# A change to a kernel

A Trainium2 kernel in raw Bass. Each change is traced through the code before it is run; then its result is given, and at the end why.

## The inputs

From the reference program:

~~~python
D_MODEL = 1024
BATCH = 1
SEQ = 256
DEPTH = 2
D_FF = 2816
NORM_EPS = 1e-6
LRU_WIDTH = 512
LRU_HEADS = 8
LRU_HEAD_DIM = LRU_WIDTH // LRU_HEADS
LRU_CONV_WIDTH = 4
LRU_C = 8.0
MLA_HEADS = 8
QK_NOPE_DIM = 64
QK_ROPE_DIM = 32
V_HEAD_DIM = 64
Q_LORA_RANK = 384
KV_LORA_RANK = 256
ROPE_THETA = 10000.0
Q_BLOCK = 128
CONV_CH = 512
CONV_WIDTH = 31
N_BRANCH = 3
IN_A = 2 * LRU_WIDTH
IN_B = Q_LORA_RANK + KV_LORA_RANK + QK_ROPE_DIM
IN_C = 2 * CONV_CH
IN_G = N_BRANCH * D_MODEL
D_IN = IN_A + IN_B + IN_C + IN_G
MAX_POS_OFFSET = 4096
N_HEADS = 16
HEAD_DIM = 64
ATTN_WIDTH = N_HEADS * HEAD_DIM
DILATED_PATTERNS = ((128, 1), (512, 4), (2048, 16))
N_GROUPS = len(DILATED_PATTERNS)
FOX_Q_BLOCK = 128
ROT_DIM = HEAD_DIM // 4
ROPE_THETA_2 = 500000.0
D_FF_2 = -(-8 * D_MODEL // (3 * 256)) * 256
RMS_EPS = 1e-6
NEG_INF = -1e30
N_MIXERS = 2
N_A_LAYERS = (DEPTH + 1) // 2
N_B_LAYERS = DEPTH // 2
_drawn_inputs = setup_inputs
def setup_inputs(seed=0):
    out = dict(first_inputs(seed))
    for name, value in second_inputs(seed + 1).items():
        if name != "x":
            out[name + "_2"] = value
    return out
def setup_inputs(seed=0):
    import zlib
    import numpy as np
    out = dict(_drawn_inputs(seed))
    spreads = {}
    factors = {'ffn1_norm': 3.658,
     'mix_norm': 2.968,
     'lru_b_gate': 8.0,
     'q_norm': 8.0,
     'kv_norm': 8.0,
     'conv_ln_g': 3.847,
     'conv_ln_b': 3.898,
     'ffn2_norm': 4.258,
     'a_norm_2': 6.989,
     'b_norm_2': 6.551,
     'ffn_norm_2': 2.667,
     'final_norm_2': 2.667}
    for name, (base, spread) in spreads.items():
        noise = np.random.default_rng([zlib.crc32(name.encode()), seed]).standard_normal(out[name].shape)
        drawn = base * np.exp(spread * noise) if base else spread * noise
        out[name] = __import__('jax').numpy.asarray(drawn.astype(out[name].dtype))
    for name, factor in factors.items():
        out[name] = (out[name] * factor).astype(out[name].dtype)
    return out
~~~

## The kernel

This version passes the check below. Parts that the changes do not touch are left out, as marked.

~~~python
from contextlib import ExitStack
import numpy as np
import concourse.bass as bass
from concourse import mybir
F32, F32R, BF16, I32 = mybir.dt.float32, mybir.dt.float32r, mybir.dt.bfloat16, mybir.dt.int32
ACT, ALU = mybir.ActivationFunctionType, mybir.AluOpType
AX = mybir.AxisListType.X
P = 128
S, D, DEPTH = 256, 1024, 2
RB = S // P
KT = D // P
FF = 2816
UNITS = FF // 256
W = 512
# ... lines 15 to 18 left out
HD, NH, GROUPS, ROT = 64, 16, 3, 16
# ... lines 20 to 29 left out
DIL_TURNS = (NORM_TURNS + [(f"{qk}{half}.{g}.{b}", "act" if qk == "q" else "dve")
                           for half in range(2) for g in range(GROUPS) for qk in "qk" for b in range(2)]
# ... lines 32 to 40 left out
DIL_UNITS = ([(f"{t}{half}.{g}", 2, "dve" if t == "v" else "act") for half in range(2) for g in range(GROUPS) for t in "qkv"]
# ... lines 42 to 51 left out
    def upto(self, name, *kinds):
        return sum(self.kind[n] in kinds for n in self.names[:self.place(name) + 1])
# ... lines 54 to 57 left out
def turn_counts(turns):
    o = Order(turns)
    return {"turn": len(turns), "thi": o.total("split"), "tdve": o.total("split", "dve"), "tact": o.total("act")}
def unit_counts(units):
    o = Order(units)
    return {"unit": len(units), "udve": o.total("dve"), "uact": o.total("act"), "slot": sum(n for _, n, _ in units)}
# ... lines 64 to 70 left out
KEYS = ("slot", "turn", "thi", "tdve", "tact", "x", "norm", "gain", "ffn", "unit", "udve", "uact", "mix", "head")
LAYER = ("ffn", "mix", "ffn")
TAIL = ("fin", "dil", "ffn", "fox", "ffn", "fin")
class Base:
    def __init__(self, per_layer, const, layer, first=False, final=False, ffn_scale=1.0):
# ... lines 76 to 80 left out
        self.slot, self.unit, self.udve, self.uact = at("slot"), at("unit"), at("udve"), at("uact")
# ... lines 82 to 99 left out
        for (before, b), (p, after) in zip(phases, phases[1:]):
# ... lines 101 to 112 left out
for _n, _c in (("ident", P), ("invf", ROPE // 2), ("upper", P), ("mask_s", 2 * P), ("mask_d0", GROUPS * P),
               ("mask_d1", 2 * GROUPS * P), ("dcos", RB * ROT // 2), ("dsin", RB * ROT // 2)):
# ... lines 115 to 119 left out
def program(nc, w_stream, gains, vecs, gate_w, chunks, b_f, fins, consts, x_in, positions, out):
    ctx = ExitStack()
    with ctx:
        def sb(name, shape, dt=F32):
            return ctx.enter_context(nc.sbuf_tensor(name, shape, dt))
        def sem(name):
            return ctx.enter_context(nc.semaphore(name))
# ... lines 127 to 136 left out
        maskb = sb("maskb", [P, 2 * P + 3 * GROUPS * P], BF16)
# ... lines 138 to 143 left out
        psum = ctx.enter_context(nc.psum_tensor("psum", [P, 8, W], F32))
# ... lines 145 to 191 left out
        d_qT, d_kT = region(2048, GROUPS * 4, S), region(2048 + 3072, GROUPS * 4, S)
        d_v = region(8192, RB, GROUPS, W)
        d_p = [[region(11264 + 1152 * b + 384 * rb, (rb + 1) * GROUPS * P) for rb in range(RB)] for b in range(2)]
        d_pt = [region(at_, 3 * GROUPS * P) for at_ in (13568, 17280)]
        d_o = region(14720, RB, D)
        x_q, x_k = region(0, RB, NH, HD + 2), region(2112, RB, NH, HD + 2)
# ... lines 198 to 206 left out
        hi_done, lo_done, slot_used = sem("hi_done"), sem("lo_done"), sem("slot_used")
# ... lines 208 to 210 left out
        udve, uact = sem("unit_out_dve"), sem("unit_out_act")
# ... lines 212 to 216 left out
        s_in, max_done, exp_done, p_turned = sem("scores_in_psum"), sem("max_done"), sem("exp_done"), sem("p_turned")
# ... lines 218 to 234 left out
        bank = lambda b: psum[:, b]
        pair = lambda u: psum[:, 2 * (u % 2):2 * (u % 2) + 2]
        tbank = lambda t: psum[:, 6 + t % 2]
        def run_phases(eng, phase):
            with eng.Fori(0, DEPTH) as layer:
                for p, b in layer_phases(layer):
                    phase(p, b)
            for p, b in tail_phases:
                phase(p, b)
        def ring(b, i):
            return (b.ring + i) % 3
        def third(b, i):
            return b.third + (b.ring + i) // 3
        def product_in(eng, b, units, name):
            eng.wait_ge(slot_used, b.slot + units.slots_upto(name))
        def unit_products(eng, b, j):
            eng.wait_ge(slot_used, b.slot + (2 if isinstance(j, int) and j == 0 else j * 3 + 1))
        def gate_up(b, j):
            if isinstance(j, int) and j == 0:
                return pair(1 if b.final else 0)
            return psum[:, 4:6]
        def place(groups, bank0, h, rb):
            n = groups * (rb + 1) * P
            if groups == 1:
                return psum[:, bank0 + h % 2, rb * P:rb * P + n]
            if rb == 0:
                return psum[:, {4: 4, 6: 5}[bank0], 0:n]
            first_bank = {4: 2, 6: 6}[bank0]
            return psum[:, first_bank:first_bank + 2].rearrange("p a b -> p (a b)")[:, 0:n]
        def item(b, groups, h, rb):
            return (b.head + h) * 2 + (2 if groups == 1 else rb + 1)
        def signal(ins, what, groups, rb):
            if groups > 1:
                ins.then_inc(what, 1)
            elif rb == RB - 1:
                ins.then_inc(what, 2)
        def scores(groups, h, rb):
            return place(groups, 4, h, rb)
        def turned_p(groups, h, rb):
            return place(groups, 6, h, rb)
        def buffers(groups):
            return 2 if groups == 1 else 1
        def output_lag(groups):
            return 4 if groups == 1 else 2
        def o_banks(groups, round_):
            return psum[:, 2 - 2 * (round_ % 2):4 - 2 * (round_ % 2)] if groups == 1 else psum[:, 0:2]
        def over(ap, n):
            return ap.unsqueeze(1).to_broadcast([ap.shape[0], n, ap.shape[1]])
        @block.sync
        def _(sp):
            sp.dma_start(posi[:], positions).then_inc(pos_in, 16)
            sp.dma_start(con[:, 0:FIRST], consts[:, 0:FIRST]).then_inc(con_in, 16)
            sp.dma_start(x[:], x_in.rearrange("(r p) c -> p r c", p=P)).then_inc(x_loaded, 16)
            sp.dma_start(gain[:], gains[0]).then_inc(gain_in, 16)
            for s in range(3):
                sp.dma_start(raw[:, s], w_stream[s]).then_inc(loaded[s], 16)
            sp.dma_start(con[:, FIRST:], consts[:, FIRST:]).then_inc(rest_in, 16)
            sp.dma_start(bf_bc, b_f.partition_broadcast(P)).then_inc(rest_in, 16)
            def load(b, i, more=0):
                sp.wait_ge(lo_done, b.slot + more + (i + 1))
                src = w_stream[bass.ds(b.slot + more + (i + 3), 1)].rearrange("a p n -> (a p) n")
                sp.dma_start(raw[:, ring(b, i)], src).then_inc(loaded[ring(b, i)], 16)
            def next_gain(b):
                sp.wait_ge(tdve, b.tdve + 4)
                src = gains[bass.ds(b.gain + 1, 1)].rearrange("a p n -> (a p) n")
                sp.dma_start(gain[:], src).then_inc(gain_in, 16)
            def ffn(b):
                for i in range(8):
                    load(b, i)
                if not b.final:
# ... lines 305 to 310 left out
                with sp.Fori(0, UNITS - 4 if b.final else UNITS - 3) as j:
                    for i in range(8, 11):
                        load(b, i, more=j * 3)
# ... lines 314 to 342 left out
        def _(act):
            def split(b, i, more=0, thirds=0):
                r = ring(b, i + 2)
                act.wait_ge(loaded[r], (third(b, i + 2) + thirds) * 16 + 16)
                if not (i == 0 and isinstance(more, int)):
                    act.wait_ge(slot_used, b.slot + more + i)
                act.activation(whi[:, r], raw[:, r], ACT.Copy).then_inc(hi_done, 1)
            def norm_hi(b, half):
                if half == 0:
                    act.wait_ge(gain_in, b.gain * 16 + 16)
                for n in (2 * half, 2 * half + 1):
                    act.wait_ge(turned, b.turn + n + 1)
                    for i in range(2):
                        ins = act.activation(xTh[:, 2 * n + i], tbank(n)[:, i * S:(i + 1) * S], ACT.Copy,
                                             scale=gain[:, 2 * n + i:2 * n + i + 1])
# ... lines 358 to 363 left out
            def hi_turns(b, plan, name, dst, gains_=None):
# ... lines 365 to 369 left out
                else:
                    for i in range(tiles):
                        ins = act.activation(dst[:, i], src[:, i * S:(i + 1) * S], ACT.Copy, scale=gains_[i])
                    ins.then_inc(thi, 1)
            def attention(b, heads, h0, groups, p_rows, p_cols):
                lag = buffers(groups)
                def turned_out(h):
                    act.wait_ge(p_turned, item(b, groups, h, 0))
                    if h >= h0 + 2:
                        act.wait_ge(pv_done, item(b, groups, h - 2, 0))
                    if groups == 1:
                        act.activation(p_cols[h % 2], psum[:, 6 + h % 2, 0:3 * P], ACT.Copy).then_inc(pt_act, 1)
                    else:
                        act.activation(p_cols[h % 2][:, 0:groups * P], turned_p(groups, h, 0), ACT.Copy).then_inc(pt_act, 1)
                for h in range(h0, h0 + heads):
                    for rb in range(RB):
                        act.wait_ge(max_done, item(b, groups, h, rb))
                        if h >= h0 + 2:
                            act.wait_ge(p_turned, item(b, groups, h - 2, rb))
                        signal(act.activation(p_rows[h % 2][rb], scores(groups, h, rb), ACT.Exp, bias=negmax[:, 2 * h + rb:2 * h + rb + 1],
                                              accum_out=den[:, rb * NH + h:rb * NH + h + 1]), exp_done, groups, rb)
                        if rb == (0 if groups > 1 else 1) and h >= h0 + lag:
                            turned_out(h - lag)
                for h in range(h0 + heads - lag, h0 + heads):
                    turned_out(h)
            def unit_wait(b, plan, name):
                product_in(act, b, plan, name)
            def ffn(b):
# ... lines 398 to 403 left out
                def silu(j):
                    unit_products(act, b, j)
                    for rb in range(RB):
                        act.activation(f_sg[:, rb], gate_up(b, j)[:, rb, 0:256], ACT.Silu, scale=rs[:, rb:rb + 1]).then_inc(silu_done, 1)
                def h_hi(j):
                    for rb in range(RB):
                        act.wait_ge(turned, b.turn + j * 2 + (5 + rb))
                        act.activation(braT[:, 0, 0:2, rb * P:(rb + 1) * P], psum[:, 6 + rb, 0:256].rearrange("p (t s) -> p t s", s=P),
                                       ACT.Copy).then_inc(thi, 1)
                def unit(j, ahead=3):
                    split(b, -1, more=j * 3, thirds=j)
                    h_hi(j - 1)
                    split(b, 0, more=j * 3, thirds=j)
                    silu(j)
                    if ahead == 3:
                        split(b, 1, more=j * 3, thirds=j)
# ... lines 420 to 432 left out
            def mix(b):
                plan, units, M = Order(MIX_TURNS), Order(MIX_UNITS), b.mix
                done = [0]
                def upto(i):
                    while done[0] <= i:
                        split(b, done[0])
                        done[0] += 1
# ... lines 440 to 445 left out
                act.activation(lt[:, 4:8], lt[:, 0:4], ACT.Exp, scale=-1.0).then_inc(lam_act, 1)
                upto(1)
                act.wait_ge(r_done, b.norm + 1)
                def rows(name, dst, scale):
                    unit_wait(b, units, name)
                    for rb in range(RB):
                        n = int(np.prod(dst[rb].shape[1:]))
                        src = pair(units.place(name))[:, rb, 0:n]
                        if len(dst[rb].shape) == 3:
                            src = src.rearrange("p (h d) -> p h d", d=dst[rb].shape[2])
                        ins = act.activation(dst[rb], src, ACT.Copy, scale=scale[:, rb:rb + 1])
                    ins.then_inc(uact, 1)
# ... lines 458 to 464 left out
                def gates(n):
                    act.wait_ge(gates_in, M * 2 + n + 1)
                    dst, name = ((gr, "bgr"), (gi, "bgi"))[n]
                    for t in range(4):
                        ins = act.activation(dst[:, t], psum[:, 4 + t // 2, (t % 2) * S:(t % 2 + 1) * S], ACT.Sigmoid, bias=vec_(name, t))
# ... lines 470 to 498 left out
                for t in range(4):
                    act.activation(ltmp[:, t], gr[:, t], ACT.Exp, scale=lexp[:, t:t + 1])
                for t in range(4):
                    ins = act.activation(gr[:, t], gr[:, t], ACT.Tanh, scale=lsc[:, t:t + 1])
# ... lines 503 to 532 left out
                attention(b, MH, 0, 1, pm, ptm)
# ... lines 534 to 549 left out
                for t in range(4):
                    ins = act.activation(cacc[:, t], cacc[:, t], ACT.Silu, bias=vec_("lnb", t), scale=vec_("lng", t))
# ... lines 552 to 566 left out
            def dil(b):
                plan, units = Order(DIL_TURNS), Order(DIL_UNITS)
                done = [0]
                def upto(i):
                    while done[0] <= i:
                        split(b, done[0])
                        done[0] += 1
# ... lines 574 to 580 left out
                for half in range(2):
# ... lines 582 to 587 left out
                    def row(g, t):
                        n, u = "qk".index(t), units.place(f"{t}{half}.{g}")
                        unit_wait(b, units, f"{t}{half}.{g}")
                        m = half * GROUPS + g - 1
                        if m >= 0:
                            act.wait_ge(turned, b.turn + plan.place(f"{t}{m // GROUPS}.{m % GROUPS}.1") + 1)
                        for rb in range(RB):
                            ins = act.activation(d_stage[:, n, rb], pair(u)[:, rb], ACT.Copy, scale=(rs8 if t == "q" else rs)[:, rb:rb + 1])
                        ins.then_inc(uact, 1)
                    for g in range(GROUPS):
                        s0 = 6 * (half * GROUPS + g)
                        upto(s0 + 1)
                        row(g, "q")
                        upto(s0 + 3)
                        row(g, "k")
                        upto(s0 + 4)
                        q_out(g)
                        upto(s0 + 5)
                    attention(b, 8, 8 * half, GROUPS, d_p, d_pt)
# ... lines 607 to 610 left out
            def fox(b):
# ... lines 612 to 614 left out
                def upto(i):
                    while done[0] <= i:
                        split(b, done[0])
                        done[0] += 1
# ... lines 619 to 625 left out
                act.activation(x_lf[:, 1], x_lf[:, 0], ACT.Exp, scale=-1.0).then_inc(fox_act, 1)
                upto(2)
                def heads_out(t, dst, half):
                    for n in range(4 * half, 4 * half + 4, 2):
                        act.wait_ge(turned, b.turn + plan.place(f"{t}{n}") + 1)
                        act.activation(dst[0:HD + 2, 2 * n:2 * n + 2], tbank(plan.place(f"{t}{n}"))[0:HD + 2].rearrange("p (t s) -> p t s", s=S),
                                       ACT.Copy).then_inc(tact, 1)
                for t, row, dst, scale in (("q", x_q, x_qT, rs8), ("k", x_k, x_kT, rs)):
                    for n in range(2):
                        u = units.place(f"{t}{n}")
                        unit_wait(b, units, f"{t}{n}")
                        for rb in range(RB):
                            ins = act.activation(row[:, rb, 8 * n:8 * n + 8, 0:HD], pair(u)[:, rb].rearrange("p (h d) -> p h d", d=HD),
                                                 ACT.Copy, scale=scale[:, rb:rb + 1])
                        ins.then_inc(uact, 1)
                        if t == "q" and n == 0:
                            act.wait_ge(fox_pe, 1)
                            c = psum[:, 4, 0:RB * NH].rearrange("p (r h) -> p r h", r=RB)
                            act.activation(x_q[:, :, :, HD + 1], c, ACT.Copy)
                            act.activation(x_k[:, :, :, HD], c, ACT.Copy, scale=-1.0).then_inc(fox_act, 1)
# ... lines 646 to 649 left out
                attention(b, NH, 0, 1, x_p, x_pt)
# ... lines 651 to 663 left out
        def _(dve):
            TS, TT, STT = dve.tensor_scalar, dve.tensor_tensor, dve.scalar_tensor_tensor
            def split(b, i, more=0):
                r = ring(b, i + 2)
                dve.wait_ge(hi_done, b.slot + more + (i + 3))
# ... lines 669 to 707 left out
            def residual(u0, scale, ready, quarters):
                for c, rb in quarters:
                    ready(c, rb)
                    xs = x[:, rb, c * W:(c + 1) * W]
                    STT(xs, pair(u0 + c)[:, rb], scale, xs, ALU.mult, ALU.add).then_inc(x_done, 1)
            def next_norm(b):
                if b.next:
                    norm_lo(b.next, 0)
            def attention(b, heads, h0, groups, p_cols, o_rows, more=lambda h: None):
                lag = buffers(groups)
                def turned_out(h):
                    if groups == 1:
                        return
                    dve.wait_ge(p_turned, item(b, groups, h, 1))
                    if h >= h0 + 2:
                        dve.wait_ge(pv_done, item(b, groups, h - 2, 1))
                    dve.tensor_copy(p_cols[h % 2][:, groups * P:], turned_p(groups, h, 1)).then_inc(pt_dve, 1)
                def o_out(h):
                    dve.wait_ge(exp_done, (b.head + h) * 2 + 2)
                    for rb in range(RB):
                        dve.reciprocal(rden[:, rb * NH + h - 7:rb * NH + h + 1], den[:, rb * NH + h - 7:rb * NH + h + 1])
                    dve.drain()
                    dve.wait_ge(pv_done, (b.head + h) * 2 + 2)
                    for rb in range(RB):
                        scale = rden[:, rb * NH + h - 7:rb * NH + h + 1].unsqueeze(2).to_broadcast([P, 8, 64])
                        ins = TT(o_rows[:, rb, (h - 7) * 64:(h + 1) * 64].rearrange("p (h d) -> p h d", d=64),
                                 o_banks(groups, (h - h0) // 8)[:, rb].rearrange("p (h d) -> p h d", d=64), scale, ALU.mult)
                    ins.then_inc(o_done, 1)
                for h in range(h0, h0 + heads):
                    for rb in range(RB):
                        dve.wait_ge(s_in, item(b, groups, h, rb))
                        signal(dve.reduce_max(negmax[:, 2 * h + rb:2 * h + rb + 1], scores(groups, h, rb), AX, negate=True),
                               max_done, groups, rb)
                    if h >= h0 + lag:
                        turned_out(h - lag)
                    more(h)
                    if h - output_lag(groups) >= h0 and (h - output_lag(groups) - h0) % 8 == 7:
                        o_out(h - output_lag(groups))
                for h in range(h0 + heads - lag, h0 + heads):
                    turned_out(h)
                more(h0 + heads)
                o_out(h0 + heads - 1)
            def unit_wait(b, plan, name):
                product_in(dve, b, plan, name)
            def ffn(b):
                if not b.early:
                    norm_lo(b, 0)
                norm_lo(b, 1)
                split(b, 0)
                split(b, 1)
# ... lines 758 to 762 left out
                def h_lo(j):
                    for rb in range(RB):
                        dve.wait_ge(thi, b.thi + j * 2 + (5 + rb))
                        rows = slice(rb * P, (rb + 1) * P)
                        TT(braT[:, 1, 0:2, rows], psum[:, 6 + rb, 0:256].rearrange("p (t s) -> p t s", s=P),
                           braT[:, 0, 0:2, rows].bitcast(F32), ALU.subtract).then_inc(tdve, 1)
                def unit(j, ahead=3):
                    split(b, -1, more=j * 3)
                    h_lo(j - 1)
                    split(b, 0, more=j * 3)
                    h_rows(j)
                    if ahead == 3:
                        split(b, 1, more=j * 3)
# ... lines 776 to 791 left out
            def mix(b):
                plan, units, M = Order(MIX_TURNS), Order(MIX_UNITS), b.mix
                done = [0]
                def upto(i):
                    while done[0] <= i:
                        split(b, done[0])
                        done[0] += 1
# ... lines 799 to 816 left out
                def biased(name, c, dst):
# ... lines 818 to 821 left out
                    for rb in range(RB):
                        ins = STT(dst[rb], pair(u)[:, rb, 0:n], rs[:, rb:rb + 1], bias[:, c % 3, 0:n], ALU.mult, ALU.add)
# ... lines 824 to 831 left out
                def merge(n):
# ... lines 833 to 837 left out
                    cols, g, y = slice(c * W, (c + 1) * W), g_row[:, c], pair(units.place(name))
# ... lines 839 to 925 left out
                attention(b, MH, 0, 1, ptm, o_mrow, more=lambda h: gate(1) if h == 1 else conv({0: 2, MH: 3}.get(h, 1)))
# ... lines 927 to 951 left out
                TT(cacc, cacc, over(psum[:, 4, 0:S], 4), ALU.subtract).then_inc(cent_done, 1)
# ... lines 953 to 955 left out
                TS(crs[:, 0], psum[:, 5, 0:S], EPS, None, ALU.add).then_inc(vare_done, 1)
# ... lines 957 to 976 left out
                last = units.slots_upto("wo1") - 1
                ready = lambda c, rb: product_in(dve, b, units, f"wo{c}")
                upto(last - 2)
                residual(units.place("wo0"), 1.0, ready, ((0, 0), (0, 1)))
                upto(last)
                next_norm(b)
                residual(units.place("wo0"), 1.0, ready, ((1, 0), (1, 1)))
            def dil(b):
                plan, units = Order(DIL_TURNS), Order(DIL_UNITS)
                done = [0]
                def upto(i):
                    while done[0] <= i:
                        split(b, done[0])
                        done[0] += 1
                if not b.early:
                    norm_lo(b, 0)
                norm_lo(b, 1)
                upto(0)
                dve.wait_ge(r_done, b.norm + 1)
                for half in range(2):
# ... lines 997 to 1016 stand in the diff
            def fox(b):
                plan, units = Order(FOX_TURNS), Order(FOX_UNITS)
                done = [0]
                def upto(i):
                    while done[0] <= i:
                        split(b, done[0])
                        done[0] += 1
                if not b.early:
                    norm_lo(b, 0)
                norm_lo(b, 1)
                upto(0)
                dve.wait_ge(r_done, b.norm + 1)
                unit_wait(b, units, "f")
                for rb in range(RB):
                    ins = STT(x_lf[:, 2, rb * NH:(rb + 1) * NH], pair(0)[:, rb, 0:NH], rs[:, rb:rb + 1], bf_bc, ALU.mult, ALU.add)
                ins.then_inc(udve, 1)
                dve.drain()
                STT(x_lf[:, 0], x_lf[:, 2], -1.0, x_lf[:, 2], ALU.mult, ALU.max).then_inc(fox_dve, 1)
                upto(1)
                dve.wait_ge(fox_act, 1)
                TS(x_lf[:, 2], x_lf[:, 2], 0.0, None, ALU.min)
                log1p(x_lf[:, 3], x_lf[:, 1], x_lf[:, 4], x_lf[:, 5], x_lf[:, 0], (-1.0, x_lf[:, 2])).then_inc(fox_dve, 1)
                for idx, (t, dst) in enumerate((("q", x_qT), ("q", x_qT), ("k", x_kT), ("k", x_kT))):
                    half = idx % 2
                    upto(2 * idx + 3)
                    for n in range(4 * half + 1, 4 * half + 4, 2):
                        copy_turn(b, plan, f"{t}{n}", dst[0:HD + 2, 2 * n:2 * n + 2], HD + 2)
                def v_out(n):
                    unit_wait(b, units, f"v{n}")
                    for rb in range(RB):
                        ins = TS(x_v[:, rb, n * W:(n + 1) * W], pair(units.place(f"v{n}"))[:, rb], rs[:, rb:rb + 1], None, ALU.mult)
                    ins.then_inc(udve, 1)
                upto(10)
                v_out(0)
                upto(12)
                attention(b, NH, 0, 1, x_pt, x_o, more=lambda h: v_out(1) if h == 1 else None)
# ... lines 1053 to 1070 left out
        def _(pool):
# ... lines 1072 to 1075 left out
            def rms(b):
# ... lines 1077 to 1081 left out
                TS(rs8, rs, HD ** -0.5, None, ALU.mult).then_inc(r_done, 1)
# ... lines 1083 to 1090 left out
            def mix(b):
# ... lines 1092 to 1113 left out
                wait(uact, b.uact + units.upto("uq1", "act"))
# ... lines 1115 to 1133 left out
            def dil(b):
                units = Order(DIL_UNITS)
                rms(b)
                for half in range(2):
                    for g in range(GROUPS):
                        for n, t in enumerate("qk"):
                            wait(uact, b.uact + units.upto(f"{t}{half}.{g}", "act"))
                            for rb in range(RB):
                                rows = d_stage[:, n, rb].rearrange("p (h d) -> p h d", d=HD)
# ... lines 1143 to 1147 left out
            def fox(b):
                wait(x_done, b.x + 4)
                pool.memset(x_q[:, :, :, HD:HD + 1], 1.0)
                pool.memset(x_k[:, :, :, HD + 1:HD + 2], 1.0).then_inc(fox_ones, 1)
# ... lines 1152 to 1191 left out
            pool.tensor_copy(maskb[:], con[:, m0:m0 + 2 * P + 3 * GROUPS * P]).then_inc(masks_done, 1)
            run_phases(pool, lambda p, b: {"ffn": rms, "mix": mix, "dil": dil, "fox": fox, "fin": rms}[p](b))
        @block.tensor
        def _(pe):
            def use(b, i, kts, cols, hi, lo, ready, dst, start, stop, more=0, order=None, done=None):
                r = ring(b, i)
                pe.wait_ge(lo_done, b.slot + more + (i + 1))
                for n, (kt, at_) in enumerate(kts):
                    ready(kt)
                    for rb in range(RB):
                        rows = slice(rb * P, (rb + 1) * P)
                        for k, (s, w) in enumerate(((hi, whi), (hi, wlo), (lo, whi))):
                            ins = pe.matmul(dst(rb), s(kt)[:, rows], w[:, r, at_:at_ + cols],
# ... lines 1205 to 1218 left out
            def x_ready(b):
                def ready(kt):
                    if kt == 2:
                        norm_turn(b, 2)
                        norm_turn(b, 3)
                    if kt % 2 == 0:
                        pe.wait_ge(tdve, b.tdve + (kt // 2 + 1))
                return ready
            xh, xl = (lambda kt: xTh[:, kt]), (lambda kt: xTl[:, kt])
            never = lambda kt: None
            def ffn(b):
# ... lines 1230 to 1232 left out
                def up(i, half, ready=never, more=0, j=1):
                    ins = use(b, i, [(4 * half + k, k * W) for k in range(4)], W, xh, xl, ready, lambda rb: gate_up(b, j)[:, rb],
                              half == 0, half == 1, more=more)
                    ins.then_inc(slot_used, 1)
                def down(i, j, more=0, first=False, last=False):
                    pe.wait_ge(tdve, b.tdve + j * 2 + 6)
                    r = ring(b, i)
                    pe.wait_ge(lo_done, b.slot + more + (i + 1))
                    for c in range(2):
                        for rb in range(RB):
# ... lines 1243 to 1245 left out
                            for t in range(2):
                                for k, (s, w) in enumerate(((hh, whi), (hh, wlo), (hl, whi))):
                                    ins = pe.matmul(pair(c)[:, rb], s(t)[:, rows], w[:, r, t * D + c * W:t * D + (c + 1) * W],
# ... lines 1249 to 1252 left out
                def turn_h(j):
                    for rb in range(RB):
                        pe.wait_ge(tdve, b.tdve + j * 2 + (3 + rb))
                        for t in range(2):
                            ins = pe.transpose(psum[:, 6 + rb, t * P:(t + 1) * P], f_h[:, rb, t * P:(t + 1) * P], ident)
                        ins.then_inc(turned, 1)
                def unit(j, first=False):
                    if not first:
                        pe.wait_ge(h_row, b.ffn * UNITS + j)
                    up(-1, 0, more=j * 3)
# ... lines 1263 to 1265 left out
                    up(0, 1, more=j * 3)
                    down(1, j - 1, more=j * 3, first=first)
# ... lines 1268 to 1289 left out
            def units_left(b, units, name):
                pe.wait_ge(uact, b.uact + units.upto(name, "act"))
                pe.wait_ge(udve, b.udve + units.upto(name, "dve"))
            def unit_free(b, units, name):
                u = units.place(name)
                if u >= 2:
                    before = units.names[u - 2]
                    if units.kind[before] == "act":
                        pe.wait_ge(uact, b.uact + units.upto(before, "act"))
                    elif units.kind[before] == "dve":
                        pe.wait_ge(udve, b.udve + units.upto(before, "dve"))
            def whole(b, units, name, i, slots, cols, hi, lo, ready, k_per_slot=4, between=None, col0=0):
                unit_free(b, units, name)
                u = units.place(name)
                for s in range(slots):
                    kts = [(s * k_per_slot + k, k * cols) for k in range(k_per_slot)]
                    ins = use(b, i + s, kts, cols, hi, lo, ready, lambda rb: pair(u)[:, rb, 0:cols], s == 0, s == slots - 1)
                    ins.then_inc(slot_used, 1)
                    if s == 0 and between:
                        between()
            def attention(b, heads, h0, groups, p_rows, p_cols, q_of, k_of, masks, v_of, before_pv=lambda: None):
                lag = buffers(groups)
                def qk(h, rb):
                    if h >= h0 + lag:
# ... lines 1314 to 1322 left out
                                            k_of(h, g)[:, 0:keys], start=False, stop=g == gs[-1])
                    signal(ins, s_in, groups, rb)
                def turn_p(h, rb):
                    pe.wait_ge(exp_done, item(b, groups, h, rb))
                    if h >= h0 + lag:
                        copied(h - lag, rb)
                    dst = turned_p(groups, h, rb)
                    for k in range(groups * (rb + 1)):
                        ins = pe.transpose(dst[:, k * P:(k + 1) * P], p_rows[h % 2][rb][:, k * P:(k + 1) * P], ident)
                    signal(ins, p_turned, groups, rb)
                def copied(h, rb):
                    if groups > 1 and rb == 1:
                        pe.wait_ge(pt_dve, h + 1)
                    else:
                        pe.wait_ge(pt_act, b.head + (h + 1))
                def pv(h, rb):
                    round_ = (h - h0) // 8
                    if h == h0 and rb == 0:
                        before_pv()
                    if (h - h0) % 8 == 0 and round_ >= o_rounds and rb == 0:
                        pe.wait_ge(o_done, o_count[0] - o_rounds + 1)
                    copied(h, rb)
                    blocks = [(g, kb) for g in range(groups) for kb in range(rb + 1)]
                    for n, (g, kb) in enumerate(blocks):
                        ins = pe.matmul(o_banks(groups, round_)[:, rb, (h % 8) * 64:(h % 8 + 1) * 64], p_cols[h % 2][:, (groups * rb + n) * P:(groups * rb + n + 1) * P],
                                        v_of(h, g, kb), start=n == 0, stop=n == len(blocks) - 1)
                    signal(ins, pv_done, groups, rb)
                    if (h - h0) % 8 == 7 and rb == RB - 1:
                        o_count[0] = o_count[0] + 1
                o_rounds = 2 if groups == 1 else 1
                def first_scores():
                    for h in range(h0, h0 + lag):
                        for rb in range(RB):
                            qk(h, rb)
                def run(first=0):
                    for h in range(h0, h0 + heads + output_lag(groups)):
                        for rb in range(RB):
                            if h0 + first <= h < h0 + heads:
                                qk(h, rb)
                            if h >= h0 + output_lag(groups):
                                pv(h - output_lag(groups), rb)
                            if groups > 1 and h0 <= h - lag < h0 + heads:
                                turn_p(h - lag, rb)
                        if groups == 1 and h0 <= h - lag < h0 + heads:
                            turn_p(h - lag, 0)
                            turn_p(h - lag, 1)
                return first_scores, run
            o_count = [0]
# ... lines 1371 to 1374 left out
            def mix(b):
# ... lines 1376 to 1380 left out
                def proj(name, i, slots=2, **kw):
                    whole(b, units, name, i, slots, W, xh, xl, ready if name == "pa0" else never, **kw)
                def lx():
                    pe.wait_ge(uact, b.uact + units.upto("pa0", "act"))
                    row_turns(b, plan, ("lx0", "lx1"), stage[:, 0])
                def gelu_():
                    pe.wait_ge(uact, b.uact + units.upto("pa1", "act"))
                    row_turns(b, plan, ("gelu0", "gelu1"), stage[:, 1])
                def gates(n):
# ... lines 1390 to 1394 left out
                    for t in range(4):
                        ins = pe.matmul(psum[:, 4 + t // 2, (t % 2) * S:(t % 2 + 1) * S], gw[:, t, n], xa[:, t], start=True, stop=True)
# ... lines 1397 to 1407 left out
                proj("pa1", 2, between=lx)
                proj("pb0", 4, between=gelu_)
                gates(0)
                whole(b, units, "pb1", 6, 1, QR + KVR + ROPE - W, xh, xl, never, k_per_slot=KT)
                proj("glu", 7, between=latents)
                latents(1)
                gates(1)
                def glu_turns():
                    pe.wait_ge(uact, b.uact + units.upto("glu", "act"))
                    row_turns(b, plan, ("glu0", "glu1"), stage[:, 0])
                proj("val", 9, between=glu_turns)
                lath, latl = (lambda t: latT[:, 0, t]), (lambda t: latT[:, 1, t])
                pe.wait_ge(tdve, b.tdve + plan.upto("lat3", "split", "dve"))
                whole(b, units, "uq0", 11, 1, QR, lath, latl, never, k_per_slot=3)
                pe.wait_ge(uact, b.uact + units.upto("val", "act"))
                row_turns(b, plan, ("val0", "val1"), stage[:, 1])
                whole(b, units, "uq1", 12, 1, QR, lath, latl, never, k_per_slot=3)
                for name, at_ in (("uk", 0), ("uv", W)):
                    unit_free(b, units, name)
                    u = units.place(name)
                    ins = use(b, 13, [(3 + k, k * D + at_) for k in range(2)], W, lath, latl, never, lambda rb: pair(u)[:, rb], True, True)
# ... lines 1429 to 1432 left out
                pe.wait_ge(uact, b.uact + units.upto("uk", "act"))
# ... lines 1434 to 1441 left out
                first_scores, run = attention(b, MH, 0, 1, pm, ptm, lambda h, g: qT[0:QK, h], lambda h, g: kT[0:QK, h],
                                              (maskb[:, P:2 * P], maskb[:, 0:2 * P]), lambda h, g, kb: v_row[:, kb, h * VD:(h + 1) * VD],
                                              before_pv=lambda: units_left(b, units, "g01"))
# ... lines 1445 to 1448 left out
                proj("g01", 16, between=start_attention)
                turns_left(b, plan, "k3")
                run(first=2)
                def branch(n, i, src):
                    whole(b, units, f"y{n // 2}{n % 2}", i, 1, W, lambda t: src[:, 0, t], lambda t: src[:, 1, t], never)
# ... lines 1454 to 1465 left out
                channel_mean(cacc, psum[:, 4, 0:S], mean_in)
                def variances():
                    pe.wait_ge(sq_done, M + 1)
                    channel_mean(csq, psum[:, 5, 0:S], var_in)
                proj("g20", 26, between=variances)
# ... lines 1471 to 1476 left out
                def second_half():
                    pe.wait_ge(merged_done, M * 2 + 2)
                    row_turns(b, plan, ("m2", "m3"), merged[:, :, W:])
                out_proj(b, plan, units, "m", 32, second_half)
            def out_proj(b, plan, units, t, i, between):
                def ready(kt):
                    if kt % 2 == 0:
                        pe.wait_ge(tdve, b.tdve + plan.upto(f"{t}{kt // 2}", "split", "dve"))
                whole(b, units, "wo0", i, 2, W, xh, xl, ready, between=between)
                whole(b, units, "wo1", i + 2, 2, W, xh, xl, never, between=lambda: norm_turns(b.next) if b.next else None)
            def dil(b):
                plan, units = Order(DIL_TURNS), Order(DIL_UNITS)
                o_count[0] = DEPTH
                if not b.early:
                    norm_turns(b)
                for half in range(2):
                    for g in range(GROUPS):
                        i = 6 * (half * GROUPS + g)
                        def turns(t, g):
                            def go():
# ... lines 1497 to 1507 stand in the diff
                    def part(t, h):
                        return t[64 * (h % 2):64 * (h % 2) + 64]
                    m = 2 * P
# ... lines 1511 to 1517 stand in the diff
                out_proj(b, plan, units, "o", 36, lambda: row_turns(b, plan, ("o2", "o3"), d_o[:, :, W:]))
            def fox(b):
                plan, units = Order(FOX_TURNS), Order(FOX_UNITS)
                o_count[0] = DEPTH + 2
                if not b.early:
                    norm_turns(b)
                whole(b, units, "f", 0, 1, NH, xh, xl, x_ready(b), k_per_slot=KT)
                def sums():
                    pe.wait_ge(fox_dve, 2)
                    lf = x_lf[:, 3].rearrange("p (r h) -> p r h", r=RB)
                    pe.matmul(psum[:, 4, 0:NH], con_("upper"), lf[:, 0], start=True, stop=True)
                    pe.matmul(psum[:, 4, NH:2 * NH], con_("upper"), lf[:, 1], start=True, stop=False)
                    pe.matmul(psum[:, 4, NH:2 * NH], ones[:], lf[:, 0], start=False, stop=True).then_inc(fox_pe, 1)
                def turns(t, src, half):
                    def go():
                        pe.wait_ge(uact, b.uact + units.upto(f"{t}{half}", "act"))
                        if t == "q" and half == 0:
                            pe.wait_ge(fox_act, 2)
                            pe.wait_ge(fox_ones, 1)
                        for n in range(4 * half, 4 * half + 4):
                            turn(b, plan, f"{t}{n}", [(i * S + rb * P, src[:, rb, 2 * n + i]) for i in range(2) for rb in range(RB)])
                    return go
                first_scores, run = attention(b, NH, 0, 1, x_p, x_pt, lambda h, g: x_qT[0:HD + 2, h], lambda h, g: x_kT[0:HD + 2, h],
                                              (maskb[:, P:2 * P], maskb[:, 0:2 * P]), lambda h, g, kb: x_v[:, kb, h * HD:(h + 1) * HD],
                                              before_pv=lambda: units_left(b, units, "v1"))
                todo = [None, turns("q", x_q, 0), turns("q", x_q, 1), turns("k", x_k, 0), turns("k", x_k, 1), first_scores]
                for n, name in enumerate(("q0", "q1", "k0", "k1", "v0", "v1")):
                    whole(b, units, name, 1 + 2 * n, 2, W, xh, xl, never, between=todo[n])
# ... lines 1546 to 1558 left out
def weight_slots(a):
# ... lines 1560 to 1600 left out
    w = a["a_w_in_2"][0].reshape(D, GROUPS, 3, NH * HD)
    for half in range(2):
        for g in range(GROUPS):
# ... lines 1604 to 1609 left out
    yield from unit(w, 3 * NH * HD, 3 * NH * HD + NH, per=KT)
# ... lines 1611 to 1615 left out
def shape_constants():
# ... lines 1617 to 1631 left out
    put("mask_d1", np.concatenate([m for g in range(GROUPS) for m in (off[g], diag[g])], axis=1))
# ... lines 1633 to 1696 left out
~~~

## The check

Each version is built for the chip and then run in the instruction-level simulator with its race detector on. The run must end, and the outputs must be finite and agree with the reference within bounds. A version can fail by a data race, a semaphore race, a deadlock, NaN or inf, wrong values, a read of memory that it has not written, or a refusal by the build. The simulator fills memory that was never written with NaN and refuses most reads of bytes that still belong to an earlier tile.

## Change 1, to the kernel above

~~~diff
--- before.py
+++ after.py
@@ -997,20 +997,24 @@
                     def k_out(g):
                         for n in range(2):
                             copy_turn(b, plan, f"k{half}.{g}.{n}", d_kT[:, g * 4 + 2 * n:g * 4 + 2 * n + 2], P)
-                    for g in range(GROUPS):
-                        s0 = 6 * (half * GROUPS + g)
-                        if g:
-                            k_out(g - 1)
-                        upto(s0 + 5)
+                    def v_out(g):
                         name = f"v{half}.{g}"
                         unit_wait(b, units, name)
                         for rb in range(RB):
                             ins = TS(d_v[:, rb, g], pair(units.place(name))[:, rb], rs[:, rb:rb + 1], None, ALU.mult)
                         ins.then_inc(udve, 1)
+                    for g in range(GROUPS):
+                        s0 = 6 * (half * GROUPS + g)
+                        if g:
+                            k_out(g - 1)
                         if g < GROUPS - 1:
+                            upto(s0 + 5)
+                            v_out(g)
                             upto(s0 + 6)
+                    upto(s0 + 4)
                     k_out(GROUPS - 1)
-                    attention(b, 8, 8 * half, GROUPS, d_pt, d_o)
+                    upto(s0 + 5)
+                    attention(b, 8, 8 * half, GROUPS, d_pt, d_o, more=lambda h: v_out(GROUPS - 1) if h == 8 * half else None)
                 for n in range(4):
                     lo_turns(b, plan, f"o{n}", xTl[:, 2 * n:2 * n + 2], xTh[:, 2 * n:2 * n + 2])
                 out_proj(b, units, upto)
@@ -1497,11 +1501,13 @@
                                 pe.wait_ge(rot_done, 2 * (half * GROUPS + g) + "qk".index(t) + 1)
                                 row_turns(b, plan, [f"{t}{half}.{g}.{n}" for n in range(2)], d_stage[:, "qk".index(t)])
                             return go
+                        def last_k(kt):
+                            if kt == 5:
+                                turns("k", GROUPS - 1)()
                         whole(b, units, f"q{half}.{g}", i, 2, W, xh, xl, x_ready(b) if i == 0 else never, between=turns("k", g - 1) if g else None)
                         whole(b, units, f"k{half}.{g}", i + 2, 2, W, xh, xl, never)
-                        whole(b, units, f"v{half}.{g}", i + 4, 2, W, xh, xl, never, between=turns("q", g))
-                    turns("k", GROUPS - 1)()
-                    units_left(b, units, f"v{half}.2")
+                        whole(b, units, f"v{half}.{g}", i + 4, 2, W, xh, xl, last_k if g == GROUPS - 1 else never, between=turns("q", g))
+                    pe.wait_ge(uact, b.uact + units.upto(f"k{half}.2", "act"))
                     turns_left(b, plan, f"k{half}.2.1")
                     if half:
                         pe.wait_ge(o_done, o_count[0])
@@ -1511,7 +1517,8 @@
                     _, run = attention(
                               b, 8, 8 * half, GROUPS, d_p, d_pt, lambda h, g: part(d_qT, h)[:, g * 4 + (h % 8) // 2], lambda h, g: part(d_kT, h)[:, g * 4 + (h % 8) // 2],
                               (maskb[:, m:m + GROUPS * P], maskb[:, m + GROUPS * P:m + 3 * GROUPS * P]),
-                              lambda h, g, kb: d_v[:, kb, g, (h % 8) * HD:(h % 8 + 1) * HD])
+                              lambda h, g, kb: d_v[:, kb, g, (h % 8) * HD:(h % 8 + 1) * HD],
+                              before_pv=lambda: units_left(b, units, f"v{half}.2"))
                     run()
                     pe.wait_ge(o_done, o_count[0])
                 row_turns(b, plan, ("o0", "o1"), d_o)
~~~

### Trace

1. The hunks in order.
 - DVE `dil`: the v drain becomes `v_out(g)`. For g = 0, 1 it stays in the loop. For g = 2 it moves into `attention` through `more`, at h == 8*half. `upto(s0 + 4)` now precedes `k_out(2)` and `upto(s0 + 5)` follows it. Touched: `d_v`, `pair(u)` banks, `udve`, `lo_done`.
 - PE `dil`, units: `last_k` runs the k turns of group 2 at kt == 5 of the last v unit. Touched: banks 6 and 7, `rot_done`, `turned`.
 - PE `dil`, wait: `units_left(b, units, f"v{half}.2")`, which waited on `uact` and `udve`, becomes a `uact` wait up to `k{half}.2`.
 - PE attention call: `before_pv` now carries the `units_left` wait.

2. Names and bindings. After the loop `s0` is 12 for half 0 and 30 for half 1. The lambda reads `half` while that half's `attention` is traced. `more(h)` is called for h0..h0+7 and again as `more(h0 + heads)`. The test h == 8*half holds once, at h = 0 and at h = 8, and the closing calls have h = 8 and h = 16 against 0 and 8. `v_out` therefore runs once per group per half, and the `udve` total is unchanged.

3. Can the moved k turns deadlock? `use` for the last v unit has slots 16 and 17 in half 0; kt = 5 is the second k-tile of slot 17. `use` waits `lo_done` >= b.slot + 18 there. On DVE, `upto(16)` ends with split index 16, which waits `hi_done` at b.slot + 19, so slot index 18 is already split when `k_out(2)` starts. PE then reaches kt = 5 without needing anything after `k_out`. `turns("k", 2)` needs `rot_done`, which needs ACT's `row(2, "k")`, which needs k's `slot_used` and splits up to `upto(15)`; those sit before the v unit. No cycle appears.

4. Does the transpose inside an open accumulation group harm it? The v accumulation is in banks 0-1 or 2-3, while `row_turns` writes through `tbank`, psum 6 or 7. The Trainium skill's PSUM page states that a start flag clears written-bits over one bank's quadrants only, so the open sum keeps its bits.

5. Which banks hold the late v unit? `DIL_UNITS` begins with q, k, v for each half and g. The place of v0.2 is 8, so `pair(8)` is banks 0-1. The place of v1.2 is 9 + 8 = 17, and 17 % 2 = 1 gives `psum[:, 2:4]`, banks 2-3. For k0.2 the place is 7 (banks 2-3), and for k1.2 it is 16 (banks 0-1).

6. Which banks does attention write before `before_pv`? With groups = 3, `scores` calls `place(3, 4, h, rb)`: rb 0 is bank 4, and rb 1 has `first_bank` 2, so banks 2-3 with 768 columns. `turned_p` takes bank 5 and banks 6-7. `o_banks` is `psum[:, 0:2]`.

7. Half 0. Score writes at (0, 1) go to banks 2-3, whose last tenant is k0.2, drained by ACT; `pe.wait_ge(uact, b.uact + units.upto("k0.2", "act"))` covers it. The v0.2 sum stays in banks 0-1, first written by `pv(0, 0)`, which calls `before_pv` and so waits `udve`. That also covers the read of `d_v`. Half 0 closes.

8. Half 1. The new wait covers k1.2 in banks 0-1. What orders PE's scores against the drain of v1.2 in banks 2-3? In `run`, h = 8: `qk(8, 0)` writes bank 4, `qk(8, 1)` writes banks 2-3. The `h >= h0 + lag` wait does not apply at h = 8. The remaining printed waits before it are `uact`, `turns_left` on k1.2.1 and `o_done` of the earlier half. `turns_left` concerns `k_out`, which DVE now issues before `v_out`, so it says nothing about the drain. The `udve` wait stands only in `before_pv`, reached at h = 10.

9. DVE in half 1 at h = 8:
   `dve.wait_ge(s_in, item(b, groups, h, rb))` for rb 0 and 1, both `reduce_max` instructions, then `more(8)`, then `v_out(2)` reading `pair(17)`. The drain is thus behind `s_in` of (8, 1), meaning PE has already put the scores of head 8 into banks 2-3. The v1.2 product is destroyed before it is read, on every schedule. `slot_used` in `unit_wait` is satisfied long before and gives no protection.

10. Is there also an unordered access? After `max_done` for (8, 1), ACT's Exp reads `scores(3, 8, 1)` in banks 2-3, and it waits on `max_done` and not on `udve`. DVE's `TS` in `v_out` reads the same banks straight after the `reduce_max` that raised `max_done`. Nothing orders the two; the PSUM page says that two engines on one bank and quadrant at once collide, reads against reads included.

11. Further on, h = 9: `qk(9, 1)` writes banks 2-3 again. Its wait lies in the left-out lines 1314 to 1322. To reuse the scores bank it needs the Exp of head 8, which `exp_done` gives; that chain runs DVE max, ACT, PE and never passes through `udve` of v1.2, which DVE issues after `max_done`. In the printed lines the next PE wait on that `udve` is `before_pv` at h = 10, rb 0, after `qk(9, 1)`. A PE write thus meets the DVE read of banks 2-3 with no order between them.

12. Remaining places. `unit_free` for wo0 (place 18) waits on place 16 and for wo1 (place 19) on place 17, both signalled. `d_v` of group 2 is rewritten in half 1 after `o_done` of half 0. Both close.

13. Weighing. Two consequences come from one cause: the lost `udve` wait before the scores of half 1. The v1.2 values are overwritten by scores, which would give wrong values in the output at the end. Earlier, at the same spot, DVE's drain of banks 2-3 is unordered with ACT's Exp on those banks and with PE's next score write. The race detector meets that while the run is still in `dil`, before any output is compared. The forecast is a failure by a data race on PSUM banks 2-3 in the second half.

Verdict before the run: it fails with a data race (chance of passing: 4 in 100).

### Result

The version failed with a data race.

~~~text
PsumBankConflict: PSUM bank conflict (core 0): Activation READ(psum) and the earlier DVE READ(psum) both use PSUM bank 2, partitions 0-31, and nothing orders them: the earlier instruction is DVE instruction #959 and engine Activation is only synchronized with DVE instructions through #958.
Prior Instruction I-3746 : DVE TensorScalarPtr wait:S[slot_used]>=240 out=[dt.float32@arena_set+9216:[[22600, 128], [1, 512]]] in=[dt.float32@psum_set+1024:[[4096, 128], [1, 512]], dt.float32@small_set+2:[[256, 128], [1, 1]]] op0=AluOpType.mult reverse0=False op1=AluOpType.bypass reverse1=False apply_transpose=False is_tensor_scalar_addr=False is_scalar_tensor_tensor=False is_tensor_tensor_scan=False negate_second_output=False 
Current Instruction I-2133 : ACT Activation wait:S[max_done]>=50 out=[dt.float32@arena_set+11648:[[22600, 128], [1, 768]], dt.float32@small_set+106:[[256, 128], [1, 1]]] in=[dt.float32@psum_set+1024:[[4096, 128], [1, 768]], dt.float32@small_set+67:[[256, 128], [1, 1]], 1, 0] func=ActivationFunctionType.Exp  update:S[exp_done]++1
~~~

## Trying a fix

Step 10 found it: the prior line, `slot_used>=240`, is `v_out(2)` reading `psum_set+1024`, bank 2; the current line's `max_done>=50` Exp reads 768 columns there. The repair must part scores from v1.2: swapping half 1's score and output banks keeps the late drain.

~~~diff
--- before.py
+++ after.py
@@ -260,5 +260,5 @@
             if rb == 0:
                 return psum[:, {4: 4, 6: 5}[bank0], 0:n]
-            first_bank = {4: 2, 6: 6}[bank0]
+            first_bank = {4: 2 - 2 * (h // 8), 6: 6}[bank0]
             return psum[:, first_bank:first_bank + 2].rearrange("p a b -> p (a b)")[:, 0:n]
         def item(b, groups, h, rb):
@@ -277,6 +277,6 @@
         def output_lag(groups):
             return 4 if groups == 1 else 2
-        def o_banks(groups, round_):
-            return psum[:, 2 - 2 * (round_ % 2):4 - 2 * (round_ % 2)] if groups == 1 else psum[:, 0:2]
+        def o_banks(groups, round_, h):
+            return psum[:, 2 - 2 * (round_ % 2):4 - 2 * (round_ % 2)] if groups == 1 else psum[:, 2 * (h // 8):2 * (h // 8) + 2]
         def over(ap, n):
             return ap.unsqueeze(1).to_broadcast([ap.shape[0], n, ap.shape[1]])
@@ -732,5 +732,5 @@
                         scale = rden[:, rb * NH + h - 7:rb * NH + h + 1].unsqueeze(2).to_broadcast([P, 8, 64])
                         ins = TT(o_rows[:, rb, (h - 7) * 64:(h + 1) * 64].rearrange("p (h d) -> p h d", d=64),
-                                 o_banks(groups, (h - h0) // 8)[:, rb].rearrange("p (h d) -> p h d", d=64), scale, ALU.mult)
+                                 o_banks(groups, (h - h0) // 8, h)[:, rb].rearrange("p (h d) -> p h d", d=64), scale, ALU.mult)
                     ins.then_inc(o_done, 1)
                 for h in range(h0, h0 + heads):
@@ -1349,5 +1349,5 @@
                     blocks = [(g, kb) for g in range(groups) for kb in range(rb + 1)]
                     for n, (g, kb) in enumerate(blocks):
-                        ins = pe.matmul(o_banks(groups, round_)[:, rb, (h % 8) * 64:(h % 8 + 1) * 64], p_cols[h % 2][:, (groups * rb + n) * P:(groups * rb + n + 1) * P],
+                        ins = pe.matmul(o_banks(groups, round_, h)[:, rb, (h % 8) * 64:(h % 8 + 1) * 64], p_cols[h % 2][:, (groups * rb + n) * P:(groups * rb + n + 1) * P],
                                         v_of(h, g, kb), start=n == 0, stop=n == len(blocks) - 1)
                     signal(ins, pv_done, groups, rb)
~~~

In half 1, rb 1 scores take banks 0-1, where k1.2 is drained behind the `uact` wait. Output takes banks 2-3 only after `before_pv` waits for v1.2's drain. Half 0 and groups == 1 stay unchanged, and wo0 and wo1 follow `o_done`. No semaphore count moves. The main risk is the left-out part of `qk`, which likely writes through `scores`; a fault hidden after half 1 is less likely. Chance of passing: 87 in 100.

The patched version passed the check.

The run confirms that swapping half 1's score and output banks ends the race, with outputs within bounds; the patched version was not run on a chip. The patch cures the fault: scores and the late v1.2 drain no longer share banks. It adds no wait and gives up neither the overlap nor any part of the change. The doubt about the left-out part of `qk` did not come true. No other printed place needs mending.

## Why change 1 failed

Two engines may not use one PSUM bank and quadrant at once, reads included, as the PSUM page of the Trainium skill states. Before the change DVE drained v before `attention`, and PE held its scores behind `units_left(b, units, f"v{half}.2")`.

A chip would be harmed too: by code order the scores overwrite three quarters of v1.2's columns before they are read, and colliding reads return wrong data.

The trace in hindsight. Step 8 decided it, by placing v1.2 and the scores of head 8 in the same banks with the `udve` wait only at h = 10; step 10 named the reported pair. Step 9 overstates: "The v1.2 product is destroyed". Scores for rb 1 cover 3·2·128 = 768 of the pair's 1024 columns, so the last 256 of rb 1 survive. Step 11 rests on left-out `qk` waits; its PE write against the DVE read is likely, was not reported by the run, and cannot arise in the patched version, where half 1's rb 1 scores use banks 0-1. Step 12 takes wo0 and wo1 as places 18 and 19 from a list partly left out. The failing run already reached half 1's attention, and the patched version ran to its end, so step 3 holds for both halves.

To carry over. When a PSUM drain is moved past the start of the next phase and its wait is moved to a later consumer, list by number, for every loop half, which banks the other engines write or read in that phase before the relocated wait, since alternating `pair(u)` can be safe in one half and not in the other.
